# Transformer layers with mixer, FFN and a final 32-expert top-four MoE layer

A Trainium2 kernel in Tile, and a series of changes to it. Each change is traced through the code, then its result is given.

The kernel takes 256 tokens as two tiles of 128 through two mixer and FFN layers, then `mixer2`, routing and a loop over 32 experts. For each expert, weight tiles arrive by DMA, TensorE runs `g1` into two PSUM banks of tag "g1", Vector and Scalar run `act`, and `g2` transposes the result and multiplies it by the down weights in "ps" banks. The pool `psum2` gives each of these two tags four slots. Experts are summed in pairs into `acc` by `combine`; the last pair is instead added in PSUM, where `carry` puts `acc` into the four banks of `fin` by an identity matmul and `end()` accumulates on top. Tile derives the semaphores and slot waits from tile accesses, and `tc.issue_after` adds order edges on one engine.

## The inputs

The reference program's inputs, by name, type and shape:

~~~text
x: float32 [1, 256, 1024]
mix_pre_norm: float32 [2, 1024]
mix_post_norm: float32 [2, 1024]
ffn_pre_norm: float32 [2, 1024]
ffn_post_norm: float32 [2, 1024]
w_in: float32 [2, 1024, 3088]
gla_w_gate_up: float32 [2, 16, 256]
gla_b_gate: float32 [2, 256]
gla_out_norm: float32 [2, 512]
attn_out_norm: float32 [2, 512]
w_out: float32 [2, 1024, 1024]
w_gate: float32 [2, 1024, 2816]
w_up: float32 [2, 1024, 2816]
w_down: float32 [2, 2816, 1024]
c_2: float32 [1, 1024]
w_ada_2: float32 [1, 1024, 6144]
b_ada_2: float32 [1, 6144]
g_pre_mix_2: float32 [1, 1024]
g_post_mix_2: float32 [1, 1024]
w_in_2: float32 [1, 1024, 3080]
b_forget_2: float32 [1, 8]
rel_bias_2: float32 [32, 8]
w_out_2: float32 [1, 1024, 1024]
g_pre_ffn_2: float32 [1, 1024]
g_post_ffn_2: float32 [1, 1024]
w_router_2: float32 [1, 1024, 32]
b_router_2: float32 [1, 32]
w_gate_up_2: float32 [1, 32, 1024, 2048]
b_gate_up_2: float32 [1, 32, 2048]
w_down_2: float32 [1, 32, 1024, 1024]
b_down_2: float32 [1, 32, 1024]
~~~

## The kernel

This version passes the check below. Parts that the changes do not touch are left out, as marked.

~~~python
import math
from contextlib import ExitStack, contextmanager
import numpy as np
import concourse.bass as bass
import concourse.tile as tile
from concourse import mybir
F32 = mybir.dt.float32
BF16 = mybir.dt.bfloat16
F32R = mybir.dt.float32r
I32 = mybir.dt.int32
U32 = mybir.dt.uint32
AF = mybir.ActivationFunctionType
ALU = mybir.AluOpType
AX = mybir.AxisListType
PSUM = bass.MemoryType.PSUM
DRAM = bass.MemoryType.DRAM
P = 128
T = 256
D = 1024
KC = D // P
DFF = 2816
NF = DFF // P
NE = 32
NEG = -1e30
EPS = 1e-6
LEVELS = (128, 64, 32, 16, 8, 4, 2)
AHEAD = 2
HOME = 99
RING2 = (-1, 0, 1, -1, 2, 3, 4, 5, 6, 7, -1, -1, 8, 9, 10, 11, 12, HOME)
EARLY = 10
NREG = 4
C_ROPE = 0
C_DIL = C_ROPE + 32
C_CAU = C_DIL + T
NCST = C_CAU + T
C_IOTA = P
def constants():
# ... lines 38 to 57 left out
    lev[:, 8 * P:] = u <= t
    for i, n in enumerate(LEVELS):
        base = t // n * n
        mid = base + n // 2
# ... lines 62 to 75 left out
    for j in range(384):
        if j <= 255:
            oh[bucket[255 - j], j] = 1.0
        else:
            oh[32, j] = NEG
    return {"idio": idio, "lev": lev, "msk": msk, "cst": c, "oh": oh, "tri": (p[:, None] < p[None, :]).astype(np.float32)}
def kernel_body(ctx, tc, I, out, stop=None, dbg=None):
    nc = tc.nc
    V, S, G, TE = nc.vector, nc.scalar, nc.gpsimd, nc.tensor
    cpool = ctx.enter_context(tc.tile_pool(name="cpool", bufs=1))
    xpool = ctx.enter_context(tc.tile_pool(name="xpool", bufs=1))
    spool = ctx.enter_context(tc.tile_pool(name="spool", bufs=4))
    ring = ctx.enter_context(tc.tile_pool(name="ring", bufs=4))
    dense = ctx.enter_context(ExitStack())
    psum = dense.enter_context(tc.tile_pool(name="psum", bufs=8, space=PSUM, reuse_waits="tile"))
    dram = ctx.enter_context(tc.tile_pool(name="dram", bufs=1, space=DRAM))
    uid = [0]
    order = {}
    def nm(s):
        uid[0] += 1
        return f"{s}_{uid[0]}"
    def ps():
        return psum.tile([P, 512], F32, tag="ps", name=nm("ps"))
    def wtile():
        return ring.tile([P, 2048], F32, tag="w", name=nm("w"))
    def small(n, tag, dtype=F32, bufs=4):
        return spool.tile([P, n], dtype, tag=tag, name=nm(tag), bufs=bufs)
    h = cpool.tile([P, 2, D], F32, tag="h", name="h")
    nc.sync.dma_start(h[:, 0, :], I["x"][0:P, :])
    idio = cpool.tile([P, 2 * P], F32, name="idio")
    nc.scalar.dma_start(idio, I["idio"])
    ident = idio[:, :P]
    mhalf = cpool.tile([P, 4], F32, name="mhalf")
    G.memset(mhalf, -0.5)
    gate = cpool.tile([P, 2, NE], F32, name="gate")
    posm = cpool.tile([P, 2, NE], F32, name="posm")
    cnt = cpool.tile([P, NE + 1], I32, name="cnt")
    pos = cpool.tile([P, 2, 192], F32R, name="pos")
    posf = pos.bitcast(F32)
    toep = dram.tile([P, 8, 384], F32, name="toep")
    modd = dram.tile([6, D], F32, name="modd")
    lastd = dram.tile([1, D], F32, name="lastd")
    homed = dram.tile([2, P, D], F32, name="homed")
    cumd = dram.tile([8, T], F32, name="cumd")
    def rstd_from(ss, width):
        n = ss.shape[1]
        r = small(4, "rstd")
        G.tensor_scalar(out=r[:, :n], in0=ss, scalar1=1.0 / width, scalar2=EPS, op0=ALU.mult, op1=ALU.add)
        G.tensor_tensor(out=r[:, :n], in0=r[:, :n], in1=mhalf[:, :n], op=ALU.pow)
        return r
    def square_sum(src, dst, scale=1.0):
        S.activation(jpool.tile([P, 512], BF16, tag="junk", name=nm("junk"))[:, :src.shape[1]], src, AF.Square, scale=scale, accum_out=dst)
    def rstd_row(halves, junk=None):
        ss, r = small(2, "ss"), small(4, "rstd")
        for i, a in enumerate(halves):
            if junk is None:
                square_sum(a, ss[:, i:i + 1], 1.0 / 32.0)
            else:
                S.activation(junk(), a, AF.Square, scale=1.0 / 32.0, accum_out=ss[:, i:i + 1])
        G.tensor_scalar(out=r[:, :1], in0=ss[:, 0:1], scalar1=ss[:, 1:2], scalar2=EPS, op0=ALU.add, op1=ALU.add)
        G.tensor_tensor(out=r[:, :1], in0=r[:, :1], in1=mhalf[:, :1], op=ALU.pow)
        return r
    def gain(row, queue=nc.scalar):
        g = npool.tile([P, D], F32, tag="gain", name=nm("gain"), bufs=3)
        queue.dma_start(g, row.partition_broadcast(P))
        return g
    def halves(a):
        return [a[:, i * 512:(i + 1) * 512] for i in range(2)]
    def normed(t, gn, dst=None, shift=None):
        xn = dst if dst is not None else npool.tile([P, D], F32, tag="xn", name=nm("xn"), bufs=3)
# ... lines 146 to 148 left out
        if gn is first_gain:
            ss = small(1, "ss1")
            S.activation(npool.tile([P, D], BF16, tag="mod", name=nm("junk")), h[:, t, :], AF.Square, accum_out=ss)
# ... lines 152 to 161 left out
        def __init__(self, hi, lo):
            self.hi, self.lo = hi, lo
        def h(self, kc, tok=slice(0, T)):
            return self.hi[kc // 4][:, kc % 4, tok]
        def l(self, kc, tok=slice(0, T)):
            return self.lo[kc // 4][:, kc % 4, tok]
# ... lines 168 to 176 left out
    def two(a):
        return [a[:, 0:4, :], a[:, 4:8, :]]
    def toks(t):
        return slice(t * P, (t + 1) * P)
    def post_norm(t, banks, gp):
        r = rstd_row(banks)
        mg = npool.tile([P, D], F32, tag="xn", name=nm("mg"), bufs=3)
# ... lines 184 to 187 left out
    class Piece:
        def __init__(self, raw, store=None):
            self.raw, self.store, self.w = raw, store, None
        def split(self):
            if self.w is None:
                if self.store is not None:
                    hi, lo = self.store()
                else:
                    hi = wsp.tile([P, 1024], F32R, tag="whi", name=nm("whi"), bufs=4)
                    lo = wsp.tile([P, 1024], F32R, tag="wlo", name=nm("wlo"), bufs=4)
# ... lines 198 to 204 left out
            return self.w
    def mm3(o, ah, al, bh, bl, first, last):
        TE.matmul(o, lhsT=ah, rhs=bh, start=first, stop=False)
        TE.matmul(o, lhsT=al, rhs=bh, start=False, stop=False)
        order[TE] = TE.matmul(o, lhsT=ah, rhs=bl, start=False, stop=last)
    def load_tok(w, c0, k0, parts=1):
        r = wtile()
        n = 4 // parts
        for k in range(0, 4, n):
            nc.sync.dma_start(r[:, 512 * k:512 * (k + n)].rearrange("p (k f) -> p k f", k=n), w[(k0 + k) * P:(k0 + k + n) * P, c0:c0 + 512].rearrange("(k p) f -> p k f", p=P))
        return [Piece(r[:, :1024]), Piece(r[:, 1024:])]
    def load_feat(w, c0):
        r = wtile()
        v = r.rearrange("p (k f) -> p k f", k=KC)
        nc.sync.dma_start(v, w[:, c0:c0 + 256].rearrange("(k p) f -> p k f", p=P))
        return [Piece(v[:, :, :P]), Piece(v[:, :, P:])]
    def load_pad(w, c0, n):
        v = wtile()[:, :KC * P].rearrange("p (k f) -> p k f", k=KC)
        G.memset(v, 0.0)
        nc.scalar.dma_start(v[:, :, :n], w[:, c0:c0 + n].rearrange("(k p) f -> p k f", p=P))
        return Piece(v)
    def mm_tok(o, x, piece, k0, nk, ks, t):
        wh, wl = piece.split()
        for k in range(2):
            kc = k0 + k
            sl = slice(k * 512, (k + 1) * 512)
            mm3(o, x.h(kc, toks(t)), x.l(kc, toks(t)), wh[:, sl], wl[:, sl], kc == ks[0], kc == ks[1])
    def mm_feat(o, x, piece):
        wh, wl = piece.split()
        for kc in range(KC):
            sl = slice(kc * P, (kc + 1) * P)
            mm3(o, wh[:, sl], wl[:, sl], x.h(kc), x.l(kc), kc == 0, kc == KC - 1)
    def side(todo, n=1):
        for _ in range(n):
            if todo:
                todo.pop(0)()
# ... lines 241 to 248 left out
        def __init__(self, wa, ca, wb, cb):
            self.at = (wa, ca), (wb, cb)
            self.pieces = None
            self.after = []
        def load(self, parts=1):
            self.pieces = [load_tok(w, c, 0, parts) + load_tok(w, c, 4, parts) for w, c in self.at]
        def ready(self):
            if self.pieces is None:
                self.load()
            with self.queued():
                for p in self.pieces[0]:
                    p.split()
        @contextmanager
        def queued(self):
            with ExitStack() as st:
                for ins in self.after:
                    st.enter_context(tc.issue_after(ins))
                yield
# ... lines 267 to 294 left out
        def __init__(self, w):
            self.w = w
            self.banks = None
        def load(self, g):
            return [(half, 4 * g + 2 * i, p) for half in range(2) for i, p in enumerate(load_tok(self.w, half * 512, 4 * g))]
# ... lines 300 to 306 left out
        def rear(self, x, t, ready=None):
            for i, (half, k0, p) in enumerate(self.back):
                mm_tok(self.banks[t][half], x, p, k0, KC, (0, KC - 1), t)
                if i == 1 and ready is not None:
                    ready()
    def attention(qT, k, v1, bias, dst):
        sa, sb, sc = [], [], []
        for u in range(4):
# ... lines 315 to 317 left out
            def scores(t=t, h0=h0, nk=nk, st=st):
                s = st["s"] = mix.tile([P, 4, T], F32, tag="s", name=nm("s"), bufs=2)
# ... lines 320 to 332 left out
            def transposes(t=t, st=st):
                s = st["s"]
                pT = st["pT"] = mix.tile([P, 2, 4, P], F32, tag="pT", name=nm("pT"), bufs=2)
# ... lines 336 to 353 left out
        return sa, sb, sc
    def qk_transpose(src, t, dst, scale=None):
        q = ps()
        for b in range(4):
# ... lines 358 to 363 left out
    def rope(src, t):
        v = src.rearrange("p (a c) -> p a c", a=8)[:, :, :16].rearrange("p a (b c) -> p a b c", b=2)
        cs = cst[:, C_ROPE + 16 * t:C_ROPE + 16 * t + 16]
        a = mix.tile([P, 8, 2, 8], F32, tag="ropea", name=nm("ra"), bufs=1)
        b = mix.tile([P, 8, 2, 8], F32, tag="ropeb", name=nm("rb"), bufs=1)
# ... lines 369 to 373 left out
    def log_sigmoid(dst, z, shape, post):
        e = mix.tile(shape, F32, tag="pT", name=nm("lse"), bufs=2)
# ... lines 376 to 381 left out
    def ada_step():
# ... lines 383 to 385 left out
        if i + half == 0:
            ada["m"] = npool.tile([P, 512], F32, tag="mod", name=nm("modm"))
            ada["c"] = npool.tile([P, 24], F32, tag="modc", name=nm("modc"))
            ada["b"] = npool.tile([24, P], F32, tag="modb", name=nm("modb"))
# ... lines 390 to 409 left out
    def mod_row(part, tag="xn", bufs=3):
        g = npool.tile([P, D], F32, tag=tag, name=nm("mod"), bufs=bufs)
        nc.scalar.dma_start(g, modd[part].partition_broadcast(P))
        return g
    def mixer1(lay, x, start, late, done, ready, gains):
        w = I["w_in"][lay]
        todo = []
        def tile_(shape, tag, bufs=1, dtype=F32):
            return mix.tile(shape, dtype, tag=tag, name=nm(tag), bufs=bufs)
        def f32r(tag, bufs=1, n=1024):
            return tile_([P, n], tag, bufs, F32R)
        def pair(tag):
            a = f32r(tag, 1, 2048)
            return a[:, :1024], a[:, 1024:]
        qT = tile_([P, 4, T], "qT")
        k = tile_([P, 2, 4, T], "kbd")[:, 0]
        def rotated(o, t):
            a = tile_([P, 512], "s", 2)
            S.copy(a, o)
            rope(a, t)
            return a
        def first(t, a, b):
            a, b = rotated(a, t), rotated(b, t)
            return lambda: (qk_transpose(a, t, qT, 0.125), qk_transpose(b, t, k))
# ... lines 434 to 440 left out
        def bias(t, heads):
            b = cst[:, C_DIL + (P if t == 0 else 0):C_DIL + T]
            return b.unsqueeze(1).to_broadcast([P, 2, (t + 1) * P])
# ... lines 444 to 481 left out
        E = [[tile_([P, 8 * P], "big", 4) for _ in range(2)] for _ in range(2)]
# ... lines 483 to 493 left out
        A = tile_([P, 2, 4, P], "A")
        X = tile_([P, 4, P], "X")
# ... lines 496 to 506 left out
            def right(v):
                return v.rearrange("p a (b n) -> p a b n", n=n)[:, :, :, n // 2:]
# ... lines 509 to 529 left out
        def levels(pr, t, lo, hi):
            for i in range(lo, hi):
                level(pr, t, i)
        def unit(pr, t):
            return [lambda: levels(pr, t, -1, 3), lambda: (levels(pr, t, 3, len(LEVELS)), cross(pr, t))]
        m = Split([], [])
        def att_out(t):
            ss = small(1, "ss1")
            square_sum(att[:, t, :], ss)
            r = rstd_from(ss, 512)
            V.scalar_tensor_tensor(att[:, t, :], att[:, t, :], r[:, 0:1], gmix[:, :512], ALU.mult, ALU.mult)
        def att_fill(t):
            if t == 0:
                m0 = tile_([P, 2, 4, T], "kbd", 1, F32R)
                m.hi.append(m0[:, 0])
                m.lo.append(m0[:, 1])
            m.fill(att[:, t, :], (0,), toks(t))
# ... lines 547 to 572 left out
        def gla_fill(t):
            if t == 0:
                for part in (m.hi, m.lo):
                    part.append(tile_([P, 4, T], "pT", 2, F32R))
            m.fill(go[t], (1,), toks(t))
# ... lines 578 to 588 left out
    def ffn1(lay, x, start, late, done, ready):
        ah = ffn.tile([P, NF, T], F32R, tag="ah", name=nm("ah"))
        al = ffn.tile([P, NF, T], F32R, tag="al", name=nm("al"))
        def store():
            return [ffn.tile([P, 1024], F32R, tag="store", name=nm("store"), bufs=8) for _ in range(2)]
        def sg_tile():
            return ffn.tile([P, 512], F32, tag="sg", name=nm("sg"), bufs=2)
        def first(t, g, u):
            a = sg_tile()
            S.activation(a, g, AF.Silu)
            V.tensor_tensor(out=a, in0=a, in1=u, op=ALU.mult)
            return lambda: Split([ah[:, 0:4, :]], [al[:, 0:4, :]]).fill(a, (0,), toks(t))
# ... lines 601 to 616 left out
        res = [[ps(), ps()], [ps(), ps()]]
        def mm_down(f, p, t, last=None):
            if last is None:
                last = f == NF - 1
# ... lines 621 to 645 left out
    def dump(src):
        nc.sync.dma_start(dbg, src)
    with ExitStack() as cx:
        jpool = cx.enter_context(tc.tile_pool(name="jpool", bufs=1))
        npool = cx.enter_context(tc.tile_pool(name="npool", bufs=1))
        wsp = cx.enter_context(tc.tile_pool(name="wsp", bufs=4))
        def xT():
            return Split(two(xpool.tile([P, KC, T], F32R, tag="xh", name=nm("xh"))), two(xpool.tile([P, KC, T], F32R, tag="xl", name=nm("xl"))))
# ... lines 654 to 661 left out
        cst = npool.tile([P, NCST], F32, name="cst")
        msk = npool.tile([P, P + 7 * 64], mybir.dt.uint8, name="msk")
        wlev = npool.tile([P, 9 * P], F32R, tag="wlev", name="wlev")
        cond = npool.tile([P, KC], F32, name="cond")
        def early():
# ... lines 667 to 669 left out
            rb = mix.tile([P, 8], F32, tag="kx", name="rb", bufs=2)
            G.memset(rb, 1.0)
            nc.gpsimd.dma_start(rb[0:NE, :], I["rel_bias"])
            oh = mix.tile([P, 384], F32, tag="X", name="oh")
# ... lines 674 to 676 left out
            rv = mix.tile([8, 384], F32, tag="gkT", name="rv")
# ... lines 678 to 680 left out
        def finish(gpost, gpre, shift, nxt):
            def done(t, banks):
                post_norm(t, banks, gpost())
                xn = normed(t, gpre(), shift=shift() if shift else None)
                return lambda: nxt.fill(xn, (0, 1), toks(t))
            return done
# ... lines 687 to 697 left out
        for lay in range(2):
# ... lines 699 to 707 left out
            with tc.tile_pool(name="mix", bufs=1, side="right", reuse_waits="tile") as mix:
# ... lines 709 to 724 left out
            with tc.tile_pool(name="ffn", bufs=1, side="right", reuse_waits="tile") as ffn:
# ... lines 726 to 729 left out
        def mixer2(x, start, late, done):
            w = I["w_in_2"]
            todo = []
            def tile_(shape, tag, bufs=1, dtype=F32):
                return mix.tile(shape, dtype, tag=tag, name=nm(tag), bufs=bufs)
            def f32r(tag, bufs=1, n=1024, pool=None):
                return (pool or mix).tile([P, n], F32R, tag=tag, name=nm(tag), bufs=bufs)
            def out_(shape, tag, dtype=F32):
                return mixb.tile(shape, dtype, tag=tag, name=nm(tag))
# ... lines 739 to 745 left out
            g["router"] = npool.tile([P, KC * NE + NE + P], F32, tag="mod", name="rc")
            for v1 in (v1_a, v1_b):
                G.memset(v1[:, :, :, 64:65], 1.0)
            def first(t, a, b):
                for v1, o in ((v1_a, a), (v1_b, b)):
                    S.copy(v1[:, t, :, :64], o.rearrange("p (a d) -> p a d", a=8))
# ... lines 752 to 770 left out
            att = [out_([P, 2, 512], "att"), npool.tile([P, 2, 512], F32, tag="xn", name="att_b", bufs=3)]
            def bias_a(t, heads):
                return fb1[:, heads, :] if t else fb0[:, heads, :]
            def bias_b(t, heads):
                return mb[:, heads, :] if t else mb[:, heads, P:]
            def evac_q(qT):
                return lambda b, o: S.activation(qT[:, b, :], o, AF.Copy, scale=0.125)
            def evac_k(k):
                return lambda b, o: V.tensor_copy(k[:, b, :], o)
# ... lines 780 to 835 left out
        def late_mix(late=late):
# ... lines 837 to 842 left out
            gf = g["gf"] = npool.tile([P, 3 * 8], F32, tag="gf", name="gf")
# ... lines 844 to 852 left out
        xm = xpool.tile([P, 2, D], F32, tag="xh", name="xm")
        xf = xpool.tile([P, KC, T], F32, tag="xl", name="xf")
        def shifted_bias():
            rc, q = g["router"], ps()
            for kc in range(KC):
                TE.matmul(q[:, :NE], lhsT=g["gf"][:, 16 + kc:17 + kc].to_broadcast([P, P]), rhs=rc[:, kc * NE:(kc + 1) * NE], start=kc == 0, stop=kc == KC - 1)
            b = rc[:, KC * NE:KC * NE + NE]
            V.tensor_tensor(out=b, in0=b, in1=q[:, :NE], op=ALU.add)
        def done(t, banks):
# ... lines 862 to 864 left out
            mg = npool.tile([P, D], F32, tag="xn", name=nm("mg"), bufs=3)
# ... lines 866 to 868 left out
            def rest():
                for i, a in enumerate(halves(mg)):
                    V.scalar_tensor_tensor(ht[i], a, r[:, 0:1], ht[i], ALU.mult, ALU.add)
                    V.tensor_tensor(out=xt[i], in0=ht[i], in1=halves(g["pre"])[i], op=ALU.mult)
                g.setdefault("r", []).append(rstd_row(ht))
# ... lines 874 to 880 left out
        def rows(t):
            for a, b in zip(halves(xm[:, t, :]), halves(g["shift"])):
                V.scalar_tensor_tensor(a, a, g["r"][t][:, 0:1], b, ALU.mult, ALU.add)
        iot = idio[:, C_IOTA:C_IOTA + NE]
        def logits(t):
            if t == 0:
                rw = g["rw"] = npool.tile([P, 512], F32, tag="xn", name="rw", bufs=3)
# ... lines 888 to 894 left out
        def route(t):
# ... lines 896 to 898 left out
            top = spool.tile([P, 8], F32, tag="top", name=nm("top"), bufs=1)
            V.max(top, lg)
            ntop = spool.tile([P, 1], F32, tag="ntop", name=nm("ntop"), bufs=2)
            V.tensor_scalar_mul(ntop, top[:, 0:1], -1.0)
            eg = spool.tile([P, 4], F32, tag="eg", name=nm("eg"), bufs=1)
            se = spool.tile([P, 1], F32, tag="se", name=nm("se"), bufs=2)
            S.activation(eg, top[:, 0:4], AF.Exp, bias=ntop[:, 0:1], accum_out=se)
            S.activation(ex, lg, AF.Exp, bias=ntop[:, 0:1])
            ix = spool.tile([P, 8], U32, tag="ix", name=nm("ix"), bufs=1)
            V.max_index(ix, top, lg)
            ixf = spool.tile([P, 8], F32, tag="ixf", name=nm("ixf"), bufs=1)
# ... lines 910 to 914 left out
        def gates(t):
            ex, se, sel = g["gates"][t]
            V.reciprocal(se, se)
            V.scalar_tensor_tensor(gate[:, t, :], ex, se[:, 0:1], sel, ALU.mult, ALU.mult)
        def onehot(dst, slot0, pm, g=None):
            order[V] = V.tensor_scalar(out=dst, in0=idio[:, C_IOTA + slot0:C_IOTA + slot0 + dst.shape[1]], scalar1=pm, scalar2=g, op0=ALU.is_equal,
                            op1=ALU.bypass if g is None else ALU.mult)
        def spread(e, ts=(0, 1)):
            for j in range(2):
                for t in ts:
                    onehot(pos[:, t, 64 * j:64 * j + 64], 0, posm[:, t, e + j:e + j + 1])
                    if e:
                        onehot(pos[:, t, P + 32 * j:P + 32 * j + 32], 64, posm[:, t, e + j:e + j + 1])
        def first_up(ts=(0, 1), kcs=range(KC)):
            for kc in kcs:
                for t in ts:
                    TE.matmul(g["xt"][kc // 4][:, P * (kc % 4):P * (kc % 4) + P], lhsT=xm[:, t, kc * P:(kc + 1) * P], rhs=posf[:, t, :P],
                              start=kc % 4 + t == 0, stop=kc % 4 + t == 4)
# ... lines 933 to 947 left out
        mixb = cx.enter_context(tc.tile_pool(name="mixb", bufs=1))
        with tc.tile_pool(name="mix", bufs=1, side="right", reuse_waits="tile") as mix:
            rear = mixer2(x, starts[4], late_mix, done)
        ring2 = ctx.enter_context(tc.tile_pool(name="ring2", bufs=1, side="right", reuse_waits="tile"))
        turn = [0]
        def etile():
            i = RING2[turn[0] % len(RING2)]
            turn[0] += 1
            if i < 0:
                return wtile()
            if i == HOME:
                return cpool.tile([P, 2048], F32, tag="h", name=nm("w2"))
            return (ring2 if i < 8 else ring3).tile([P, 2048], F32, tag=f"w{i}", name=nm("w2"))
        class Expert:
            def __init__(self, up, down, split=False, queue=nc.sync):
                self.up, self.down, self.ws, self.wd, self.split, self.queue = up, down, [], [], split, queue
            def load(self, n):
                for _ in range(n):
# ... lines 966 to 969 left out
                    else:
# ... lines 971 to 974 left out
                        else:
                            self.queue.dma_start(r.rearrange("p (k f) -> p k f", k=2), self.down(k).rearrange("(p k) f -> p k f", k=2))
                        self.wd.append(r)
            def rest(self):
                self.load(KC + KC // 2 - len(self.ws) - len(self.wd))
        def expert(e):
            return Expert(lambda kc: I["w_gate_up"][e, kc * P:(kc + 1) * P, :], lambda b: I["w_down_2"][e, b * 256:(b + 1) * 256, :], e == NE - 1)
        first = expert(0)
        first.load(EARLY)
# ... lines 984 to 986 left out
    with ExitStack() as cx:
        mo = cx.enter_context(tc.tile_pool(name="mo", bufs=2, reuse_waits="tile"))
        for t in range(2):
            nc.scalar.dma_start(homed[t], h[:, t, :])
        bb = mo.tile([P, 2, 512], F32R, name="bb", bufs=1)
        now = mo.tile([P, 9, NE], F32, name="now", bufs=1)
        qe = mo.tile([P, 2, NE], F32, name="qe", bufs=1)
        xmh = mo.tile([P, 2, D], F32R, name="xmh", bufs=1)
        xml = xpool.tile([P, 2, D], F32R, tag="xl", name="xml")
        mo2 = cx.enter_context(tc.tile_pool(name="mo2", bufs=2, reuse_waits="tile"))
        V.tensor_tensor(out=qe.rearrange("p a e -> p (a e)"), in0=ident[:, :64], in1=ident[:, 64:], op=ALU.add)
        ring3 = cx.enter_context(tc.tile_pool(name="ring3", bufs=1, reuse_waits="tile"))
        def g1(banks, xt, ws, kcs):
            for kc in kcs:
                for b in range(2):
                    for a in range(2):
                        c0 = b * D + a * 512
                        order[TE] = TE.matmul(banks[b][64 * a:64 * a + 64, :], lhsT=xt[:, kc, :], rhs=ws[kc][:, c0:c0 + 512], start=kc == 0, stop=kc == KC - 1)
        ARMS = [mybir.EngineType.PE, mybir.EngineType.Activation, mybir.EngineType.DVE]
        def load_bias():
            ball = mo.tile([P, 2, 512], F32, tag="yh", name="ball", bufs=1)
            with tc.issue_after(held):
                for i in range(2):
                    nc.sync.dma_start(ball[64 * i:64 * i + 64], I["b_gate_up"].rearrange("(b r) f -> r b f", b=2))
            S.copy(bb, ball)
            V.tensor_sub(bb[64:], ball[64:], bb[64:].bitcast(F32))
        def bias(banks, e):
            pick = mo.tile([P, 2, 64], F32R, tag="pick", name=nm("pick"), bufs=1)
            order[G] = G.tensor_copy(pick, qe[:, :, e:e + 1].to_broadcast([P, 2, 64]))
            for b in range(2):
                TE.matmul(banks[b], lhsT=pick.rearrange("p a n -> p (a n)"), rhs=bb[:, b, :], start=False, stop=False)
        def act(a, banks, gs=None):
            gl, ln = banks
            V.tensor_scalar(out=a, in0=gl, scalar1=7.0, scalar2=None, op0=ALU.min)
            order[S] = S.activation(gl, a, AF.Sigmoid, scale=1.702)
            V.tensor_scalar(out=ln, in0=ln, scalar1=7.0, scalar2=-7.0, op0=ALU.min, op1=ALU.max)
            if gs is None:
                V.tensor_tensor(out=a, in0=a, in1=gl, op=ALU.mult)
            else:
                V.scalar_tensor_tensor(a, a, gs, gl, ALU.mult, ALU.mult)
            order[V] = V.scalar_tensor_tensor(a, ln, 1.0, a, ALU.add, ALU.mult)
        def g2(a, wd, y, j):
            q = ps()
            av = a.rearrange("p (b n k) -> p b k n", b=2, k=2)
            for i in range(4):
                TE.transpose(q[:, i * P:(i + 1) * P], av[:, i // 2, i % 2, :], ident)
            aT = mo2.tile([P, 4, P], F32, tag="aT", name=nm("aT"), bufs=1)
            S.copy(aT.rearrange("p a b -> p (a b)"), q)
            qs = [ps(), ps()]
            at = [slice(64 * (b ^ j), 64 * (b ^ j) + 64) for b in range(2)]
            for f in range(KC):
                for b, q in enumerate(qs):
                    c0 = (f % 2) * D + b * 512
                    TE.matmul(q[at[b], :], lhsT=aT[:, f % 4, 64 * (f // 4):64 * (f // 4) + 64], rhs=wd[f // 2][:, c0:c0 + 512], start=f == 0, stop=f == KC - 1)
            for b, q in enumerate(qs):
                S.copy(y[0][at[b], b, :], q[at[b], :])
                V.tensor_tensor(out=y[1][at[b], b, :], in0=q[at[b], :], in1=y[0][at[b], b, :].bitcast(F32), op=ALU.subtract)
        def places():
            pT = mo2.tile([P, 2, T], F32R, tag="pT", name=nm("pT"), bufs=2)
            q = ps()
            for t in range(2):
                TE.transpose(q[:, t * P:(t + 1) * P], posf[:, t, :P], ident)
            S.copy(pT[:, 0, :], q[:, :T])
            S.copy(pT[0:64, 1, :], q[64:128, :T])
            V.tensor_copy(pT[64:128, 1, :], q[0:64, :T])
            return pT
        def slot_gates(e):
            q = ps()
            for t in range(2):
                TE.matmul(q[:, 0:2], lhsT=posf[:, t, :P], rhs=gate[:, t, e:e + 2], start=t == 0, stop=t == 1)
            gs = mo2.tile([P, 2], F32, tag="gs", name=nm("gs"), bufs=2)
            for j in range(2):
                for i, copy in enumerate((S.copy, V.tensor_copy)):
                    copy(gs[64 * i:64 * i + 64, j:j + 1], q[64 * j:64 * j + 64, j:j + 1])
            return gs
        def turned(pT, pg):
            n = pg.shape[2]
            q = ps()
            for t in range(2):
                TE.transpose(q[0:n, t * P:(t + 1) * P], pg[:, t, :], ident)
            S.copy(pT[0:n, :], q[0:n, :T])
        def sums(q, pT, y, t, b, first):
            for i in range(2):
                TE.matmul(q, lhsT=pT[:, b, toks(t)], rhs=y[i][:, b, :], start=first and i == 0, stop=i == 1)
        def combine(pT, y):
            for t in range(2):
                for b, a in enumerate(halves(acc[:, t, :])):
                    q = ps()
                    sums(q, pT, y, t, b, True)
                    V.tensor_tensor(out=a, in0=a, in1=q, op=ALU.add)
        def carry(banks, again=False):
            for t in range(2):
                for a, q in zip(halves(acc[:, t, :]), banks[t]):
                    if again:
                        TE.matmul(q, lhsT=ident, rhs=a, start=False, stop=True)
                    TE.matmul(q, lhsT=ident, rhs=a, start=True, stop=False)
        def extra_xt(slot0, pm):
            op = mo.tile([P, 2, 32], F32R, tag="opos", name=nm("opos"), bufs=1)
            for t in range(2):
                onehot(op[:, t, :], slot0, pm(t))
            xt = mo2.tile([P, KC, 32], F32, tag="aT", name=nm("oxt"), bufs=1)
            q = ps()
            for kc in range(KC):
                for t in range(2):
                    for i, part in enumerate((xmh, xml)):
                        TE.matmul(q[:, 32 * kc:32 * kc + 32], lhsT=part[:, t, kc * P:(kc + 1) * P], rhs=op[:, t, :], start=t + i == 0, stop=t + i == 2)
            S.copy(xt.rearrange("p k n -> p (k n)"), q[:, :KC * 32])
            return xt
        def extra_in(a, xt, sel, ws):
            banks = [ps()[:, :256] for _ in range(2)]
            for b in range(2):
                for i in range(4):
                    TE.matmul(banks[b][32 * i:32 * i + 32, :], lhsT=sel(i // 2).to_broadcast([P, 32]),
                              rhs=bb[:, b, 256 * (i % 2):256 * (i % 2) + 256].bitcast(F32), start=True, stop=False)
            for kc in range(KC):
                for b in range(2):
                    for i in range(4):
                        c0 = b * D + 256 * i
                        TE.matmul(banks[b][32 * i:32 * i + 32, :], lhsT=xt[:, kc, :], rhs=ws[kc][:, c0:c0 + 256], start=False, stop=kc == KC - 1)
            act(a, banks)
        def combine4(pT, y):
            for t in range(2):
                for i in range(4):
                    q, r, a = ps()[:, :256], slice(32 * i, 32 * i + 32), acc[:, t, 256 * i:256 * i + 256]
                    TE.matmul(q, lhsT=pT[r, toks(t)], rhs=y[r, :], start=True, stop=True)
                    V.tensor_tensor(out=a, in0=a, in1=q, op=ALU.add)
        def copies4(v):
            return v.unsqueeze(1).to_broadcast([P, 4, 32])
        def extra_out(a, slot0, pm, gt, wd, pg=None):
            if pg is None:
                pg = mo2.tile([P, 512], F32, tag="g", name=nm("opg"), bufs=1)[:, :256]
            pg = pg.rearrange("p (a b) -> p a b", a=2)
            for t in range(2):
                V.tensor_scalar(out=pg[:, t, :].rearrange("p (a b) -> p a b", a=4), in0=copies4(idio[:, C_IOTA + slot0:C_IOTA + slot0 + 32]),
                                scalar1=pm(t), scalar2=gt(t), op0=ALU.is_equal, op1=ALU.mult)
            q = ps()
            for j in range(2):
                TE.transpose(q[:, j * P:(j + 1) * P], a.rearrange("p (n k) -> p k n", k=2)[:, j, :], ident)
            aT = mo2.tile([P, 4, P], F32, tag="aT", name=nm("oaT"), bufs=1)
            aT, oy = aT[:, :2, :], aT[:, 2:, :].rearrange("p a b -> p (a b)")
            S.copy(aT.rearrange("p a b -> p (a b)"), q[:, :256])
            oT = mo2.tile([P, T], F32, tag="oT", name=nm("oT"), bufs=1)
            turned(oT, pg)
            q = ps()[:, :256]
            for f in range(KC):
                for i in range(4):
                    c0 = (f % 2) * D + 256 * i
                    TE.matmul(q[32 * i:32 * i + 32, :], lhsT=aT[:, f % 2, 32 * (f // 2):32 * (f // 2) + 32], rhs=wd[f // 2][:, c0:c0 + 256], start=f == 0, stop=f == KC - 1)
            S.copy(oy, q)
            combine4(oT, oy)
        def pick_up(banks=None):
            n, c = (2, 192) if banks is None else (4, P)
            if banks is None:
                banks = [ps() for _ in range(4)]
                for kc in range(KC):
                    for t in range(2):
                        for i, part in enumerate((xmh, xml)):
                            TE.matmul(banks[kc // 2][:, 192 * (kc % 2):192 * (kc % 2) + 192], lhsT=part[:, t, kc * P:(kc + 1) * P], rhs=pos[:, t, :],
                                      start=kc % 2 + t + i == 0, stop=kc % 2 + t + i == 3)
            x = mo.tile([P, KC, 192], F32, tag="xt", name=nm("xt"), bufs=1)
            for i, q in enumerate(banks):
                (V.tensor_copy if i % 2 else S.copy)(x[:, n * i:n * i + n, :c], q[:, :n * c].rearrange("p (a b) -> p a b", a=n))
            return x
        def begin(e, w):
            banks = [psum.tile([P, 512], F32, tag="g1", name=nm("g1")) for _ in range(2)]
            xe = xt[:, :, 64 * (e % 2):64 * (e % 2) + 64]
            g1(banks, xe, w.ws, range(AHEAD))
            if e:
                bias(banks, e)
            return w, banks, xe, xt[:, :, P + 32 * (e % 2):P + 32 * (e % 2) + 32]
        def many(spare):
            most = nc.values_load(cmax[0:1, 0:1], min_val=0, max_val=2 * T)
            with tc.If(most > 96):
                V.tensor_scalar_add(now[:, 0:2, :], posm, -96.0)
                V.tensor_copy(now[:, 2:4, :], gate)
                V.tensor_copy(now[:, 4:6, :], qe)
                V.tensor_copy(now[:, 6, :], cnt[:, :NE])
                V.tensor_scalar_add(now[:, 6, 0:1], now[:, 6, 0:1], 32.0)
                V.tensor_scalar_add(now[:, 7:9, :], posm, -224.0)
                add = spool.tile([P, 2, 1], F32, tag="eg", name="add", bufs=1)
                V.tensor_scalar(out=add, in0=posm[:, :, 0:1], scalar1=0.0, scalar2=32.0, op0=ALU.is_gt, op1=ALU.mult)
                for i in (0, 7):
                    V.tensor_tensor(out=now[:, i:i + 2, 0:1], in0=now[:, i:i + 2, 0:1], in1=add, op=ALU.add)
                a1, pg = spare[:, :256], spare[:, 256:]
                with tc.For_i(0, NE, 1) as ei:
                    one = spool.tile([1, 1], I32, tag="ne", name="one", bufs=2)
                    V.tensor_copy(one, now[0:1, 6, 0:1])
                    with tc.If(nc.values_load(one[0:1, 0:1], min_val=0, max_val=2 * T) > 96):
                        w = Expert(lambda kc: I["w_gate_up"][bass.ds(ei, 1), kc * P:(kc + 1) * P, :].rearrange("o p f -> (o p) f"),
                                   lambda b: I["w_down_2"][bass.ds(ei, 1), b * 256:(b + 1) * 256, :].rearrange("o p f -> (o p) f"))
                        w.rest()
                        for c in range(6):
                            pm = lambda t: now[:, 7 * (c // 4) + t, 0:1]
                            extra_in(a1, extra_xt(32 * (c % 4), pm), lambda q: now[:, 4 + q, 0:1], w.ws)
                            extra_out(a1, 32 * (c % 4), pm, lambda t: now[:, 2 + t, 0:1], w.wd, pg)
                    for i in range(0, 9, 3):
                        then = mo2.tile([P, T], F32, tag="oT", name="then", bufs=1)[:, :3 * NE].rearrange("p (a e) -> p a e", a=3)
                        V.tensor_copy(then[:, :, :NE - 1], now[:, i:i + 3, 1:])
                        V.tensor_copy(now[:, i:i + 3, :NE - 1], then[:, :, :NE - 1])
                carry(fin)
                end()
        def counts(e):
            return nc.values_load_multi_w_load_instructions(cnt[0:1, e:e + NREG], engines=ARMS, min_val=0, max_val=T,
                                                            skip_runtime_bounds_check_because="they are compared with constants and nothing else")[1]
        xt = pick_up(g["xt"])
        dense.close()
        psum = ctx.enter_context(tc.tile_pool(name="psum2", bufs=4, space=PSUM))
        first.rest()
        nxt = begin(0, first)
        with tc.issue_after(order[TE].ins):
            ahead = places(), slot_gates(0)
            ns = counts(0)
        y = last = None
        for e in range(NE):
            j = e % 2
            w, banks, xe, xs = nxt
            if e % NREG == 0 and e:
                ns = later
            n = ns[e % NREG]
            if j == 0:
                pT, gs = ahead
            if j and e + 1 < NE:
                spread(e + 1)
            if e == 0:
                nw = expert(1)
                nw.load(len(RING2) - KC - KC // 2)
                held = order["load"].ins
                load_bias()
                g1(banks, xe, w.ws, range(AHEAD, KC - 1))
                bias(banks, 0)
            g1(banks, xe, w.ws, range(KC - 1 if e == 0 else AHEAD, KC))
            through = order[TE].ins
            if e + 1 < NE:
                nw = expert(e + 1) if e else nw
                nw.rest()
            a = mo2.tile([P, 512], F32, tag="g", name=nm("g"), bufs=1)
            act(a, banks, gs[:, j:j + 1])
            if e == 0:
                with tc.issue_after(order[S].ins), tc.issue_after(order[V].ins):
                    for t in range(2):
                        S.copy(xmh[:, t, :], xm[:, t, :])
                        V.tensor_sub(xml[:, t, :], xm[:, t, :], xmh[:, t, :].bitcast(F32))
                acc = xpool.tile([P, 2, D], F32, tag="xh", name="acc")
                G.memset(acc, 0.0)
            more = mo2.tile([P, 256], F32, tag="og", name=nm("og"), bufs=1)
            pm, gt = (lambda t: posm[:, t, e:e + 1]), (lambda t: gate[:, t, e:e + 1])
            sel = lambda q: qe[:, q, e:e + 1]
            if e:
                with tc.If(n > 64):
                    extra_in(more, xs if e > 1 else extra_xt(64, pm), sel, w.ws)
            if e + 1 == NE:
                gp2 = mo.tile([P, KC * 192], F32, tag="xt", name="gp2", bufs=1)
                gp2, spare = gp2[:, :D], gp2[:, D:D + 512]
                nc.scalar.dma_start(gp2, lastd[0].partition_broadcast(P))
                home = etile().rearrange("p (t d) -> p t d", t=2)
                for t in range(2):
                    nc.sync.dma_start(home[:, t, :], homed[t])
                cmax = spool.tile([1, 1], I32, tag="ne", name="cmax", bufs=2)
                V.scalar_tensor_tensor(cmax, cnt[0:1, 0:1], 32.0, cnt[0:1, NE:NE + 1], ALU.add, ALU.max)
            with tc.issue_after(through):
                if e % NREG == NREG // 2 and e + NREG // 2 < NE:
# ... lines 1248 to 1251 left out
                if j == 0:
                    if last is not None:
                        combine(*last)
                    if e == NE // 2:
                        g4, bd = [mo.tile([P, 2, 512], F32, tag=tag, name=nm(tag), bufs=1) for tag in ("yh", "yl")]
                        g4, bd = g4[:, :, :P], bd[:, 0, :256]
                        gT = mo2.tile([P, T], F32, tag="oT", name="gT", bufs=1)
# ... lines 1259 to 1262 left out
                        combine4(gT, bd)
                    y = [mo.tile([P, 2, 512], F32R, tag=tag, name=nm(tag), bufs=1) for tag in ("yh", "yl")]
                if e + 1 == NE:
                    fin = [[psum.tile([P, 512], F32, tag="g1", name=nm("fin")) for _ in range(2)] for _ in range(2)]
                    carry(fin)
            g2(a, w.wd, y, j)
            if e:
                with tc.If(n > 64):
                    extra_out(more, 64, pm, gt, w.wd)
                    if e + 1 == NE:
                        carry(fin, True)
            if e + 1 < NE:
                nxt = begin(e + 1, nw)
            if j:
                last = pT, y
        place = turn[0]
        def end():
            r = []
            turn[0] = place
            res = etile().rearrange("p (t d) -> p t d", t=2)
            for t in range(2):
                for b, q in enumerate(fin[t]):
                    sums(q, *last, t, b, False)
                r.append(rstd_row(fin[t], lambda: mo2.tile([P, 512], F32, tag="g", name=nm("junk"), bufs=1)))
                for a, q, g in zip(halves(res[:, t, :]), fin[t], halves(gp2)):
                    V.tensor_tensor(out=a, in0=q, in1=g, op=ALU.mult)
            for t in range(2):
                for a, b, o in zip(halves(res[:, t, :]), halves(home[:, t, :]), halves(out[t * P:(t + 1) * P, :])):
                    V.scalar_tensor_tensor(a, a, r[t][:, 0:1], b, ALU.mult, ALU.add)
                    nc.sync.dma_start(o, a)
        end()
        many(spare)
def quarters(b):
    return b.reshape(b.shape[0], 4, -1).transpose(1, 0, 2).reshape(4 * b.shape[0], -1)
# ... lines 1297 to 1309 left out
_OUTS = [((T, D), "float32")]
def kernel(**inputs):
    import concourse.bacc as _bacc
    from concourse.bass_utils import run_bass_kernel_spmd as _run
    nc = _bacc.Bacc("TRN2", target_bir_lowering=False, num_devices=1)
    arrays, aps = {}, {}
    for name, a in layout(inputs).items():
        a = np.ascontiguousarray(a)
        arrays[f"in_{name}_dram"] = a
        aps[name] = nc.dram_tensor(f"in_{name}_dram", a.shape, mybir.dt.from_np(a.dtype), kind="ExternalInput").ap()
    out = nc.dram_tensor("out_0_dram", (T, D), F32, kind="ExternalOutput").ap()
    with tile.TileContext(nc) as tc:
        with ExitStack() as ctx:
            kernel_body(ctx, tc, aps, out)
    r = _run(nc, [arrays], core_ids=[0])
    return r.results[0]["out_0_dram"].reshape(1, T, D)
~~~

## The check

Each version is built for the chip and then run in the instruction-level simulator with its race detector on. The run must end, and the outputs must be finite and agree with the reference within bounds. A version can fail by a data race (a PSUM bank conflict among them), a semaphore race, a deadlock, NaN or inf, wrong values, a read of memory that it has not written, or a refusal by the build. The simulator fills memory that was never written with NaN and refuses most reads of bytes that still belong to an earlier tile. Tile gives a tile its slot at its first write; tiles of one tag take their slots in the order in which the code first writes them, while other ready work may be reordered; a deadlock over slots is found when the kernel is built.

## Change 1, to the kernel above

~~~diff
--- before.py
+++ after.py
@@ -25,6 +25,7 @@
 EPS = 1e-6
 LEVELS = (128, 64, 32, 16, 8, 4, 2)
 AHEAD = 2
+MIDWAY = 5
 HOME = 99
 RING2 = (-1, 0, 1, -1, 2, 3, 4, 5, 6, 7, -1, -1, 8, 9, 10, 11, 12, HOME)
 EARLY = 10
@@ -1025,7 +1026,7 @@
             else:
                 V.scalar_tensor_tensor(a, a, gs, gl, ALU.mult, ALU.mult)
             order[V] = V.scalar_tensor_tensor(a, ln, 1.0, a, ALU.add, ALU.mult)
-        def g2(a, wd, y, j):
+        def g2(a, wd, y, j, between=None):
             q = ps()
             av = a.rearrange("p (b n k) -> p b k n", b=2, k=2)
             for i in range(4):
@@ -1074,9 +1075,10 @@
                     q = ps()
                     sums(q, pT, y, t, b, True)
                     V.tensor_tensor(out=a, in0=a, in1=q, op=ALU.add)
-        def carry(banks, again=False):
-            for t in range(2):
-                for a, q in zip(halves(acc[:, t, :]), banks[t]):
+        def carry(banks, again=False, ts=(0, 1), bs=(0, 1)):
+            for t in ts:
+                for b in bs:
+                    a, q = acc[:, t, b * 512:(b + 1) * 512], banks[t][b]
                     if again:
                         TE.matmul(q, lhsT=ident, rhs=a, start=False, stop=True)
                     TE.matmul(q, lhsT=ident, rhs=a, start=True, stop=False)
@@ -1214,7 +1216,14 @@
                 load_bias()
                 g1(banks, xe, w.ws, range(AHEAD, KC - 1))
                 bias(banks, 0)
-            g1(banks, xe, w.ws, range(KC - 1 if e == 0 else AHEAD, KC))
+            if e + 1 == NE:
+                g1(banks, xe, w.ws, range(AHEAD, MIDWAY))
+                fin = [[psum.tile([P, 512], F32, tag="g1", name=nm("fin")) for _ in range(2)] for _ in range(2)]
+                with tc.issue_after(order[TE].ins):
+                    carry(fin, ts=(0,))
+                    g1(banks, xe, w.ws, range(MIDWAY, KC))
+            else:
+                g1(banks, xe, w.ws, range(KC - 1 if e == 0 else AHEAD, KC))
             through = order[TE].ins
             if e + 1 < NE:
                 nw = expert(e + 1) if e else nw
@@ -1263,9 +1272,8 @@
                         combine4(gT, bd)
                     y = [mo.tile([P, 2, 512], F32R, tag=tag, name=nm(tag), bufs=1) for tag in ("yh", "yl")]
                 if e + 1 == NE:
-                    fin = [[psum.tile([P, 512], F32, tag="g1", name=nm("fin")) for _ in range(2)] for _ in range(2)]
-                    carry(fin)
-            g2(a, w.wd, y, j)
+                    carry(fin, ts=(1,), bs=(0,))
+            g2(a, w.wd, y, j, (lambda: carry(fin, ts=(1,), bs=(1,))) if e + 1 == NE else None)
             if e:
                 with tc.If(n > 64):
                     extra_out(more, 64, pm, gt, w.wd)
@@ -1280,9 +1288,12 @@
             r = []
             turn[0] = place
             res = etile().rearrange("p (t d) -> p t d", t=2)
+            pT, y = last
+            for b in range(2):
+                for i in range(2):
+                    for t in range(2):
+                        TE.matmul(fin[t][b], lhsT=pT[:, b, toks(t)], rhs=y[i][:, b, :], start=False, stop=i == 1)
             for t in range(2):
-                for b, q in enumerate(fin[t]):
-                    sums(q, *last, t, b, False)
                 r.append(rstd_row(fin[t], lambda: mo2.tile([P, 512], F32, tag="g", name=nm("junk"), bufs=1)))
                 for a, q, g in zip(halves(res[:, t, :]), fin[t], halves(gp2)):
                     V.tensor_tensor(out=a, in0=q, in1=g, op=ALU.mult)
~~~

The change moves `fin`'s allocation and first-half `carry` into the last expert's `g1`, splits the other carries by bank, passes `g2` a `between` callable, and reorders the closing matmuls in `end()`. Two things are to be checked: whether every bank of `fin` receives its `start=True` carry before `end()` accumulates into it, and whether the "g1" slots for `fin` come free without PE waiting on itself.

`carry(fin, ts=(0,))` opens `fin[0][0]` and `fin[0][1]`, and `carry(fin, ts=(1,), bs=(0,))` opens `fin[1][0]`. The carry for `fin[1][1]` exists only in the lambda passed as `between`. The diff adds `between=None` to the signature of `g2`, but no line of its body calls it, so that bank never gets this carry.

The slots themselves come free. `fin[0]` takes the pair that `act` of expert 30 released, and `fin[1]` takes the pair that `act` of expert 31 releases. Of PE's work, those reads need only instructions issued earlier, so PE does not wait on itself.

The first access to `fin[1][1]` is therefore a `start=False` matmul, in `carry(fin, True)` if the `tc.If(n > 64)` body runs, otherwise in `end()`. Accumulating reads the destination, whose bytes are still those of expert 31's `g1` bank from `begin`; the simulator refuses that read. A chip would be harmed too: by the Trainium skill's "PSUM — Partial Sum Buffer", a matmul without the clear adds where bits are set, and `g1` set them.

Verdict: it reads memory that it has not written, or goes out of bounds.

Result: the version read memory that it had not written, or went out of bounds.

~~~text
RuntimeError: Attempt to read data for psum tensor fin_2870_17115 (id: 1061) accessed memory that's potentially conflicting with
  - g1_2865_17087 (line 1153, 
~~~

## Change 2, to the kernel above

~~~diff
--- before.py
+++ after.py
@@ -25,6 +25,7 @@
 EPS = 1e-6
 LEVELS = (128, 64, 32, 16, 8, 4, 2)
 AHEAD = 2
+MIDWAY = 5
 HOME = 99
 RING2 = (-1, 0, 1, -1, 2, 3, 4, 5, 6, 7, -1, -1, 8, 9, 10, 11, 12, HOME)
 EARLY = 10
@@ -1025,13 +1026,16 @@
             else:
                 V.scalar_tensor_tensor(a, a, gs, gl, ALU.mult, ALU.mult)
             order[V] = V.scalar_tensor_tensor(a, ln, 1.0, a, ALU.add, ALU.mult)
-        def g2(a, wd, y, j):
+        def g2(a, wd, y, j, between=None):
             q = ps()
             av = a.rearrange("p (b n k) -> p b k n", b=2, k=2)
             for i in range(4):
-                TE.transpose(q[:, i * P:(i + 1) * P], av[:, i // 2, i % 2, :], ident)
+                turned_a = TE.transpose(q[:, i * P:(i + 1) * P], av[:, i // 2, i % 2, :], ident)
             aT = mo2.tile([P, 4, P], F32, tag="aT", name=nm("aT"), bufs=1)
             S.copy(aT.rearrange("p a b -> p (a b)"), q)
+            if between is not None:
+                with tc.issue_after(turned_a.ins):
+                    between()
             qs = [ps(), ps()]
             at = [slice(64 * (b ^ j), 64 * (b ^ j) + 64) for b in range(2)]
             for f in range(KC):
@@ -1074,9 +1078,10 @@
                     q = ps()
                     sums(q, pT, y, t, b, True)
                     V.tensor_tensor(out=a, in0=a, in1=q, op=ALU.add)
-        def carry(banks, again=False):
-            for t in range(2):
-                for a, q in zip(halves(acc[:, t, :]), banks[t]):
+        def carry(banks, again=False, ts=(0, 1), bs=(0, 1)):
+            for t in ts:
+                for b in bs:
+                    a, q = acc[:, t, b * 512:(b + 1) * 512], banks[t][b]
                     if again:
                         TE.matmul(q, lhsT=ident, rhs=a, start=False, stop=True)
                     TE.matmul(q, lhsT=ident, rhs=a, start=True, stop=False)
@@ -1214,7 +1219,14 @@
                 load_bias()
                 g1(banks, xe, w.ws, range(AHEAD, KC - 1))
                 bias(banks, 0)
-            g1(banks, xe, w.ws, range(KC - 1 if e == 0 else AHEAD, KC))
+            if e + 1 == NE:
+                g1(banks, xe, w.ws, range(AHEAD, MIDWAY))
+                fin = [[psum.tile([P, 512], F32, tag="g1", name=nm("fin")) for _ in range(2)] for _ in range(2)]
+                with tc.issue_after(order[TE].ins):
+                    carry(fin, ts=(0,))
+                    g1(banks, xe, w.ws, range(MIDWAY, KC))
+            else:
+                g1(banks, xe, w.ws, range(KC - 1 if e == 0 else AHEAD, KC))
             through = order[TE].ins
             if e + 1 < NE:
                 nw = expert(e + 1) if e else nw
@@ -1263,9 +1275,8 @@
                         combine4(gT, bd)
                     y = [mo.tile([P, 2, 512], F32R, tag=tag, name=nm(tag), bufs=1) for tag in ("yh", "yl")]
                 if e + 1 == NE:
-                    fin = [[psum.tile([P, 512], F32, tag="g1", name=nm("fin")) for _ in range(2)] for _ in range(2)]
-                    carry(fin)
-            g2(a, w.wd, y, j)
+                    carry(fin, ts=(1,), bs=(0,))
+            g2(a, w.wd, y, j, (lambda: carry(fin, ts=(1,), bs=(1,))) if e + 1 == NE else None)
             if e:
                 with tc.If(n > 64):
                     extra_out(more, 64, pm, gt, w.wd)
@@ -1280,9 +1291,12 @@
             r = []
             turn[0] = place
             res = etile().rearrange("p (t d) -> p t d", t=2)
+            pT, y = last
+            for b in range(2):
+                for i in range(2):
+                    for t in range(2):
+                        TE.matmul(fin[t][b], lhsT=pT[:, b, toks(t)], rhs=y[i][:, b, :], start=False, stop=i == 1)
             for t in range(2):
-                for b, q in enumerate(fin[t]):
-                    sums(q, *last, t, b, False)
                 r.append(rstd_row(fin[t], lambda: mo2.tile([P, 512], F32, tag="g", name=nm("junk"), bufs=1)))
                 for a, q, g in zip(halves(res[:, t, :]), fin[t], halves(gp2)):
                     V.tensor_tensor(out=a, in0=q, in1=g, op=ALU.mult)
~~~

The change starts `fin`'s carries inside the last expert's `g1`, runs the final bank's carry through `between` behind `g2`'s transposes, and reorders the closing matmuls in `end()`. Two things are to be checked: whether the "g1" slots of `fin[1]` are released by `act` without a cycle through the `issue_after` edges, and whether all four `fin` banks hold the complete `acc` before `end()` adds to them.

Tag "g1" has four slots. When expert 31 runs, its own `banks` hold two, and the other two were last read by `act` of expert 30, so `fin[0]` takes those. `fin[1]` needs expert 31's pair. The last reader of `gl` is `V.scalar_tensor_tensor(a, a, gs, gl, ALU.mult, ALU.mult)`, and of `ln` the final write of `a`. Both need PE only up to `through`. The edges run from matmul kc=4 to the `fin[0]` carries, from `through` to `fin[1][0]`, and from `turned_a` to `fin[1][1]`. Each points back to earlier PE work, and the transposes already wait for the final `a`. No circle closes.

The last additions to `acc` before these carries come from `combine(*last)` and `extra_out` at e=30; at e=31 the `j == 0` block is skipped. The three calls open 2 + 1 + 1 banks with `start=True`. If expert 31 overflows, `extra_out` changes `acc` and `carry(fin, True)` restarts all four. `end()` then issues eight `start=False` matmuls, two per bank, the same products as `sums`. Each `fin` tile is its own bank, so interleaving them clears nothing.

Verdict: it passes the check.

Result: the version passed the check.

## Change 3, on top of change 2

~~~diff
--- before.py
+++ after.py
@@ -1249,7 +1249,12 @@
             if e + 1 == NE:
                 gp2 = mo.tile([P, KC * 192], F32, tag="xt", name="gp2", bufs=1)
                 gp2, spare = gp2[:, :D], gp2[:, D:D + 512]
-                nc.scalar.dma_start(gp2, lastd[0].partition_broadcast(P))
+                nc.scalar.dma_start(gp2[0:1, :], lastd)
+                with tc.issue_after(through):
+                    for a in halves(gp2):
+                        q = ps()
+                        TE.matmul(q, lhsT=mhalf[0:1, 0:1].to_broadcast([1, P]), rhs=a[0:1, :], start=True, stop=True)
+                        S.activation(a, q, AF.Copy, scale=-2.0)
                 home = etile().rearrange("p (t d) -> p t d", t=2)
                 for t in range(2):
                     nc.sync.dma_start(home[:, t, :], homed[t])
~~~

The change loads `lastd` into one row of `gp2` and spreads it over the partitions with matmuls against `mhalf` and scaled `S.activation` copies. Two things are to be checked: whether each half of `gp2` equals `lastd` on all 128 partitions when `end()` reads it, and whether the "xt" slot and the `ps()` banks become free without a wait cycle behind `through`.

`mhalf` holds -0.5 and `gp2[0:1, :]` holds `lastd`. A matmul with one contraction row writes -0.5 times that row on 128 partitions, and `scale=-2.0` restores it; two halves of 512 cover D = 1024. Tile orders the DMA, the matmul and the copy by their accesses, so `gp2` is right.

The "xt" slot was last read by `g1` and `extra_in` of expert 31, both earlier in the code. Each `ps()` bank is drained by its own `S.activation`. `through` is an earlier PE matmul, so no wait cycle forms.

The loop `for a in halves(gp2):` stands in the expert loop's body, where `a` already names the `mo2` tile that `act(a, banks, gs[:, j:j + 1])` filled. After it, `a` is `gp2[:, 512:1024]`, also 128 by 512. The later `g2(a, w.wd, y, j, ...)` therefore transposes the second half of `lastd` in place of expert 31's gated activations. Its products fill expert 31's halves of `y`, and `end()` adds them through `pT` to every token in that expert's slots. The values are finite and ordered, but wrong.

Verdict: it gives wrong values.

Result: the version gave wrong values.

~~~text
output 0 (1, 256, 1024): relative error 1.174e-01 (under 2e-2 is asked for); farthest at (0, 111, 967): -1.9683794975280762 for -18.2962703704834
~~~

## Change 4, on top of change 2

~~~diff
--- before.py
+++ after.py
@@ -1275,8 +1275,8 @@
                         combine4(gT, bd)
                     y = [mo.tile([P, 2, 512], F32R, tag=tag, name=nm(tag), bufs=1) for tag in ("yh", "yl")]
                 if e + 1 == NE:
-                    carry(fin, ts=(1,), bs=(0,))
-            g2(a, w.wd, y, j, (lambda: carry(fin, ts=(1,), bs=(1,))) if e + 1 == NE else None)
+                    carry(fin, ts=(1,))
+            g2(a, w.wd, y, j)
             if e:
                 with tc.If(n > 64):
                     extra_out(more, 64, pm, gt, w.wd)
~~~

The change carries both banks of `fin[1]` before the last `g2` and calls `g2` without its `between` argument. Two things are to be checked: whether `act`'s last reads of both `banks` release their "g1" slots without depending on PE work queued behind these carries, and whether all four `fin` banks are opened with `start=True` before `carry(fin, True)` and `end()` use them.

`act` reads `gl` for the last time in `V.scalar_tensor_tensor(a, a, gs, gl, ALU.mult, ALU.mult)` and `ln` in `order[V] = V.scalar_tensor_tensor(a, ln, 1.0, a, ALU.add, ALU.mult)`. Their inputs are the `g1` sums, complete at `through`, and `gs`, made for the pair beforehand. The single "g" slot that `a` takes was last read by transposes of expert 30, issued before `begin(31)`. So both "g1" slots of expert 31 are released by Vector work that, of PE's work, needs only instructions ahead of the carries. The two carries of `fin[1]` wait for that work, and the transposes in `g2` behind them need the same final `a`. So these carries wait for no PE instruction queued after them.

`carry(fin, ts=(0,))` opens `fin[0][0]` and `fin[0][1]`. `carry(fin, ts=(1,))` takes the default `bs=(0, 1)` and opens `fin[1][0]` and `fin[1][1]`: four banks, each with `start=True`. With `between` left at `None`, `g2` skips its call, so none is opened twice before `carry(fin, True)`. `acc` gains nothing at e=31 before these carries, since `combine` runs only for `j == 0` and `extra_out` of expert 31 comes after them. `carry(fin, True)` and `end()` come later and find all four banks open.

Verdict: it passes the check.

Result: the version passed the check.
